# A change to a kernel

A Trainium2 kernel in Tile. Each change is traced through the code before it is run; then its result is given, and at the end why.

## The inputs

From the reference program:

~~~python
D_MODEL = 1024
BATCH = 1
SEQ = 1024
DEPTH = 2
GRID_W = 64
CTX_LEN = 256
Q_BLOCK = 128
ROPE_BASE = 10000.0
LN_EPS = 1e-5
RMS_EPS = 1e-6
DEEPNORM_ALPHA = (2.0 * DEPTH) ** 0.25
DEEPNORM_BETA = (8.0 * DEPTH) ** -0.25
DA_HEADS = 4
DA_QK = 64
DA_V = 128
DA_WIDTH = DA_HEADS * DA_V
DA_SCALE = DA_QK ** -0.5
MLA_HEADS = 8
MLA_Q_RANK = 256
MLA_KV_RANK = 128
MLA_NOPE = 64
MLA_ROPE = 32
MLA_V = 64
MLA_WIDTH = MLA_HEADS * MLA_V
MLA_SCALE = (MLA_NOPE + MLA_ROPE) ** -0.5
ML_HEADS = 4
ML_DH = 128
ML_WIDTH = ML_HEADS * ML_DH
ML_CONV = 5
ML_CHUNK = 128
NA_HEADS = 8
NA_DH = 64
NA_WIDTH = NA_HEADS * NA_DH
NA_ROWS = 8
NA_COLS = 16
NA_SCALE = NA_DH ** -0.5
EVEN_WIDTH = DA_WIDTH + MLA_WIDTH
ODD_WIDTH = ML_WIDTH + NA_WIDTH
EVEN_SPLIT = [DA_HEADS * DA_QK] * 4 + [DA_WIDTH, MLA_Q_RANK, MLA_KV_RANK, MLA_ROPE, EVEN_WIDTH]
ODD_SPLIT = [2 * ML_WIDTH, ML_WIDTH, ML_WIDTH, 4 * ML_HEADS, NA_WIDTH, NA_WIDTH, NA_WIDTH, ODD_WIDTH]
EVEN_IN = sum(EVEN_SPLIT)
def setup_inputs(seed: int = 0) -> dict:
    key = jax.random.key(seed)
    ks = iter(jax.random.split(key, 32))
    def nrm(shape, scale):
        return jax.random.normal(next(ks), shape, F32) * scale
    d = D_MODEL
    return {
        'x': nrm((BATCH, SEQ, d), 1.0),
        'c': nrm((BATCH, d), 1.0),
        'ctx': nrm((BATCH, CTX_LEN, d), 1.0),
        'c_ctx': nrm((d,), 1.0),
        'ada_w': nrm((DEPTH, d, 3 * d), d ** -0.5),
        'ada_b': nrm((DEPTH, 3 * d), 0.02),
        'ln_g': 1.0 + nrm((DEPTH, d), 0.01),
        'ln_b': nrm((DEPTH, d), 0.01),
        'ev_w_in': nrm((N_EVEN, d, EVEN_IN), d ** -0.5),
        'ev_b_in': nrm((N_EVEN, EVEN_IN), 0.01),
        'da_lambda': nrm((N_EVEN, 4, DA_QK), 0.1),
        'da_subln_g': 1.0 + nrm((N_EVEN, DA_V), 0.01),
        'mla_q_norm_g': 1.0 + nrm((N_EVEN, MLA_Q_RANK), 0.01),
        'mla_kv_norm_g': 1.0 + nrm((N_EVEN, MLA_KV_RANK), 0.01),
        'mla_w_uq': nrm((N_EVEN, MLA_Q_RANK, MLA_HEADS * (MLA_NOPE + MLA_ROPE)), MLA_Q_RANK ** -0.5),
        'mla_w_ukv': nrm((N_EVEN, MLA_KV_RANK, MLA_HEADS * (MLA_NOPE + MLA_V)), MLA_KV_RANK ** -0.5),
        'ev_w_out': nrm((N_EVEN, EVEN_WIDTH, d), EVEN_WIDTH ** -0.5 * DEEPNORM_BETA),
        'od_w_in': nrm((N_ODD, d, ODD_IN), d ** -0.5),
        'od_b_in': nrm((N_ODD, ODD_IN), 0.01),
        'ml_conv_w': nrm((N_ODD, ML_CONV, 2 * ML_WIDTH), ML_CONV ** -0.5),
        'ml_conv_b': nrm((N_ODD, 2 * ML_WIDTH), 0.01),
        'ml_f_bias': jnp.linspace(3.0, 6.0, ML_HEADS, dtype=F32) + nrm((N_ODD, 2, ML_HEADS), 0.01),
        'ml_norm_g': 1.0 + nrm((N_ODD, ML_WIDTH), 0.01),
        'na_rpb': nrm((N_ODD, NA_HEADS, 2 * NA_ROWS - 1, 2 * NA_COLS - 1), 0.02),
        'od_w_out': nrm((N_ODD, ODD_WIDTH, d), ODD_WIDTH ** -0.5 * DEEPNORM_BETA),
    }
def setup_inputs(seed=0):
    import zlib
    import numpy as np
    out = dict(_drawn_inputs(seed))
    spreads = {}
    factors = {'ada_b': 6.656,
     'ln_g': 4.048,
     'ln_b': 4.136,
     'ev_b_in': 8.0,
     'da_lambda': 7.164,
     'da_subln_g': 29.278,
     'mla_q_norm_g': 8.0,
     'mla_kv_norm_g': 8.0,
     'mla_w_uq': 4.413,
     'od_b_in': 8.0,
     'ml_conv_w': 4.746,
     'ml_conv_b': 64.0,
     'ml_f_bias': 3.529,
     'ml_norm_g': 64.0,
     'na_rpb': 47.964}
    for name, (base, spread) in spreads.items():
        noise = np.random.default_rng([zlib.crc32(name.encode()), seed]).standard_normal(out[name].shape)
        drawn = base * np.exp(spread * noise) if base else spread * noise
        out[name] = jnp.asarray(drawn.astype(out[name].dtype))
    for name, factor in factors.items():
        out[name] = (out[name] * factor).astype(out[name].dtype)
    return out
~~~

## The kernel

This version passes the check below. Parts that the changes do not touch are left out, as marked.

~~~python
import math
from contextlib import ExitStack
import numpy as np
import concourse.bass as bass
import concourse.tile as tile
from concourse import bass_utils, mybir
from concourse._compat import with_exitstack
F32 = mybir.dt.float32
FR = mybir.dt.float32r
AF = mybir.ActivationFunctionType
ALU = mybir.AluOpType
AX = mybir.AxisListType
PSUM = bass.MemoryType.PSUM
DRAM = bass.MemoryType.DRAM
P = 128
D = 1024
KT = D // P
NLAT = 1024
NCTX = 256
NT = NLAT + NCTX
TILES = NT // P
LT = NLAT // P
TG = [(0, 4), (4, 4), (8, 2)]
QG = [(2 * g, 0 if g < 4 else 8) for g in range(5)]
WC = 264
EVEN_IN = 2976
ODD_IN = 4624
RMS_EPS = 1e-6
LN_EPS = 1e-5
ALPHA = 4.0 ** 0.25
# ... lines 31 to 37 stand in the diff
C_SELB = 258
C_LOW = C_SELB + 256
C_UPP = C_LOW + 128
C_N = C_UPP + 128
def shape_constants():
    cst = np.zeros((P, C_N), np.float32)
    cst[:, C_ID:C_ID + P] = np.eye(P)
    cst[:, C_ONE:C_ONE + P] = 1.0
    for g in range(4):
        for j in range(2):
            cst[32 * g + j, C_SEL + j] = 1.0
            cst[32 * g + j, C_SELB + j * P:C_SELB + (j + 1) * P] = 1.0
    i = np.arange(P)
    cst[:, C_LOW:C_LOW + P] = i[:, None] <= i[None, :]
    cst[:, C_UPP:C_UPP + P] = i[:, None] >= i[None, :]
    def table(dim):
        t = np.arange(NLAT)
        row = (t // 64).astype(np.float32)
        col = (t % 64).astype(np.float32)
        nf = dim // 4
        freqs = (np.float32(10000.0) ** (-np.arange(nf, dtype=np.float32) / np.float32(nf))).astype(np.float32)
        ang = np.concatenate([row[:, None] * freqs, col[:, None] * freqs], axis=-1).astype(np.float32)
        c, s = np.cos(ang), np.sin(ang)
        return np.concatenate([c, c, -s, s], axis=-1).astype(np.float32)
    rope = np.concatenate([table(64), table(32)], axis=-1)
    win = np.zeros((P, 2, 3, 32), np.float32)
    for cq in range(16):
        for ty, (c, c0) in enumerate(((cq, 0), (16 + cq, 8), (48 + cq, 32))):
            cs = min(max(c - 8, 0), 48)
            inside = (np.arange(32) + c0 >= cs) & (np.arange(32) + c0 < cs + 16)
            win[cq * 8:(cq + 1) * 8, 0, ty] = inside
            win[cq * 8:(cq + 1) * 8, 1, ty] = np.where(inside, 0.0, NEG)
    return {"cst": cst, "rope": np.ascontiguousarray(rope), "win": win}
@with_exitstack
def hybrid_kernel(ctx, tc, t, out, dbg=None):
    nc = tc.nc
    V, S, G, T = nc.vector, nc.scalar, nc.gpsimd, nc.tensor
    dma = nc.sync.dma_start
    def space(**kw):
        return tc.tile_pool(reuse_waits="tile", **kw)
    const = ctx.enter_context(space(name="const", bufs=1))
    dram = ctx.enter_context(tc.tile_pool(name="scratch", bufs=1, space=DRAM))
    cst = const.tile([P, C_N], F32, name="cst")
# ... lines 81 to 137 left out
    def ada_load(l, j, pool):
        r = []
        for half in range(2):
# ... lines 141 to 143 left out
            r.append(w)
# ... lines 145 to 177 left out
    def modulated(l, xt, t0, hi, lo, pool, psum):
        n = len(xt) * P
        c = 0 if t0 < LT else 1
        for k in range(KT):
# ... lines 182 to 185 left out
            S.activation(out=h[:, :n], in_=ps[:, :n], func=AF.Identity,
                         scale=mods[l][:, 8 + k, c:c + 1], bias=mods[l][:, k, c:c + 1])
# ... lines 188 to 192 left out
        def tile(self, shape, dt, name):
            return self.pool.tile(shape, dt, name=self.tag, bufs=self.bufs)
    ring = [ctx.enter_context(space(name="wring", bufs=1)), None]
    turn = [0]
    def weights(src, n, scale=1.0):
        src = src if isinstance(src, list) else [src]
        pool = ring[turn[0] % 2]
        turn[0] += 1
        hi = pool.tile([P, KT, WC], FR, name="whi")[:, :, :n]
        lo = pool.tile([P, KT, WC], FR, name="wlo")[:, :, :n]
        for k0 in (0, 4):
# ... lines 204 to 209 left out
            halves(hi[:, k0:k0 + 4], lo[:, k0:k0 + 4], raw, scale)
        return hi, lo
    def staging(n):
        return ring[0].tile([P, 4 * WC], F32, name="raw")[:, :n]
    def halves(hi, lo, raw, scale=1.0, eng=G):
        if scale != 1.0:
            S.activation(out=hi, in_=raw, func=AF.Copy, scale=scale)
            V.scalar_tensor_tensor(out=lo, in0=raw, scalar=scale, in1=hi.bitcast(F32), op0=ALU.mult, op1=ALU.subtract)
            return
        S.copy(out=hi, in_=raw)
        eng.tensor_tensor(out=lo, in0=raw, in1=hi.bitcast(F32), op=ALU.subtract)
    class Ahead:
        def __init__(self, items):
            self.items, self.queue = list(items), []
        def start(self):
            if self.items:
                self.queue.append(self.items.pop(0)())
        def __next__(self):
            if not self.queue:
                self.start()
            self.start()
            return self.queue.pop(0)
    def product(ps, ahi, alo, bhi, blo, nk=KT):
        for k in range(nk):
            T.matmul(ps, ahi(k), bhi(k), start=k == 0, stop=False)
            T.matmul(ps, ahi(k), blo(k), start=False, stop=False)
            T.matmul(ps, alo(k), bhi(k), start=False, stop=k == nk - 1)
    w_in0 = t["ev_w_in"][0]
    evac_turn = [0]
    def evac(out_, in_, share=(1, 1)):
        evac_turn[0] += 1
        if evac_turn[0] % sum(share) < share[0]:
            S.copy(out=out_, in_=in_)
        else:
            V.tensor_copy(out=out_, in_=in_)
    def parts(pool, ps, rows, n, scale=1.0):
        hi = pool.tile([P, 512], FR, name="eh", bufs=2)[0:rows, :n]
        lo = pool.tile([P, 512], FR, name="el", bufs=2)[0:rows, :n]
        S.activation(out=hi, in_=ps, func=AF.Copy, scale=scale)
        V.scalar_tensor_tensor(out=lo, in0=ps, scalar=scale, in1=hi.bitcast(F32), op0=ALU.mult, op1=ALU.subtract)
        return hi.bitcast(F32), lo.bitcast(F32)
    def keys_of(tt):
        k0 = 0 if tt < LT else LT
        return k0, NT - k0 * P
    class Pipeline:
        def __init__(self, order, tails=()):
            self.order, self.tails = order, list(tails)
            self.steps = []
        def push(self, u, st):
            self.steps.append((u, st, {}))
            self.slot(len(self.steps) - 1)
        def slot(self, n):
            for lag, phase in self.order:
                if 0 <= n - lag < len(self.steps):
                    u, st, x = self.steps[n - lag]
                    g = getattr(u, phase)(st, x)
                    if g is not None:
                        self.tails.append(g)
            for g in list(self.tails):
                if next(g, g) is g:
                    self.tails.remove(g)
        def drain(self):
            n = len(self.steps)
            while n < len(self.steps) + max(l for l, _ in self.order) or self.tails:
                self.slot(n)
                n += 1
    class Unit:
        def operands(self, pool):
            self.pool = pool
            o = pool.tile([P, 8, NT], FR, name="o")
            return [[o[:, 2 * i + a, :] for a in range(2)] for i in range(4)]
    class Differential(Unit):
        def __init__(self, h):
            self.h = h
        def load(self, pool):
            h = self.h
            r = slice(64 * (h % 2), 64 * (h % 2) + 64)
            self.q, self.kh, self.kl, _ = self.operands(pool)
            for b in range(2):
                for i in range(2):
                    hb = slice(64 * i, 64 * i + 64)
                    dma(out=self.q[b][hb, :].bitcast(F32), in_=s_qk[b][i][h // 2, r, :])
                    dma(out=self.kh[b][hb, :].bitcast(F32), in_=s_qk[2 + b][0][h // 2, r, :])
                    dma(out=self.kl[b][hb, :].bitcast(F32), in_=s_qk[2 + b][1][h // 2, r, :])
            self.v = self.pool.tile([P, TILES, P], F32, name="v")
            dma(out=self.v, in_=s_v[:, h * P:(h + 1) * P].rearrange("(a p) n -> p a n", p=P))
            self.gate = pool.tile([P, NT], F32, name="gt")
            dma(out=self.gate, in_=s_gate[h])
        def steps(self):
            return list(range(TILES))
        def scores(self, tt, x):
            k0, w = keys_of(tt)
            x["w"], x["p"] = w, []
            for b in range(2):
                s = psb.tile([P, 1536], F32, name="s", bufs=2)
                ql = self.q[b][:, tt * P:(tt + 1) * P]
                for n0, nn in key_cuts(w):
                    ks = slice(k0 * P + n0, k0 * P + n0 + nn)
                    T.matmul(s[:, n0:n0 + nn], ql, self.kh[b][:, ks], start=True, stop=False)
                    T.matmul(s[:, n0:n0 + nn], ql, self.kl[b][:, ks], start=False, stop=True)
                x["p"].append(exponentials(s, highest(s, w), w))
        def exps(self, tt, x):
            pass
        def scale(self, tt, x):
            w, ((p1, z1), (p2, z2)) = x["w"], x["p"]
            if tt == 0:
                self.r1 = at.tile([P, TILES], F32, name="r1", bufs=2)
            V.reciprocal(out=self.r1[:, tt:tt + 1], in_=z1)
            ratio = at.tile([P, 1], F32, name="ratio", bufs=4)
            V.reciprocal(out=ratio, in_=z2)
            V.scalar_tensor_tensor(out=ratio, in0=ratio, scalar=z1, in1=nlam, op0=ALU.mult, op1=ALU.mult)
            V.scalar_tensor_tensor(out=p1[:, :w], in0=p2[:, :w], scalar=ratio, in1=p1[:, :w],
                                   op0=ALU.mult, op1=ALU.add)
        def turn(self, tt, x):
            x["pt"] = transposed(x["p"][0][0], x["w"], (1, 0))
        def back(self, tt, x):
            pt = x["pt"]
            k0, w = keys_of(tt)
            nch = w // P
            if tt == 0:
                self.oo, self.sq = wide("oo"), wide("sq")
            o = ptp.tile([P, 512], F32, name="tp")
            for c in range(nch):
                T.matmul(o[:, :P], self.v[:, k0 + c, :], pt[:, c, :], start=c == 0, stop=c == nch - 1)
            sl = slice(tt * P, (tt + 1) * P)
            S.activation(out=self.sq[:, sl], in_=o[:, :P], func=AF.Square)
            V.tensor_tensor(out=self.oo[:, sl], in0=o[:, :P], in1=self.gate[:, sl], op=ALU.mult)
            return self.finish() if tt == TILES - 1 else None
        def finish(self):
            oo = self.oo
            yield
            ms = ptp.tile([P, 512], F32, name="tp")
            for tt in range(TILES):
                T.matmul(ms[:, tt:tt + 1], self.sq[:, tt * P:(tt + 1) * P], ones[:, 0:1], start=True, stop=True)
            rs = at.tile([P, TILES], F32, name="rs", bufs=2)
            V.scalar_tensor_tensor(out=rs, in0=ms[:, :TILES], scalar=1.0 / P, in1=self.r1, op0=ALU.mult, op1=ALU.mult)
            V.tensor_tensor(out=rs, in0=rs, in1=self.r1, op=ALU.mult)
            V.tensor_scalar(out=rs, in0=rs, scalar1=RMS_EPS, scalar2=None, op0=ALU.add)
            G.tensor_tensor(out=rs, in0=rs, in1=mhalf[:, 0:TILES], op=ALU.pow)
            V.tensor_tensor(out=rs, in0=rs, in1=self.r1, op=ALU.mult)
            yield
            for t0, n in TG:
                dg = at.tile([P, 512], F32, name="dg", bufs=1)
                for i in range(n):
                    G.tensor_scalar(out=dg[:, i * P:(i + 1) * P], in0=ident, scalar1=rs[:, t0 + i:t0 + i + 1],
                                    scalar2=1.0, op0=ALU.mult, op1=ALU.mult)
                yield
                sl = slice(t0 * P, (t0 + n) * P)
                ps = ptp.tile([P, 512], F32, name="tp")
                for i in range(n):
                    T.matmul(ps[:, i * P:(i + 1) * P], ones, dg[:, i * P:(i + 1) * P], start=True, stop=True)
                yy = at.tile([P, 512], F32, name="yy", bufs=2)[:, :n * P]
                V.scalar_tensor_tensor(out=yy, in0=oo[:, sl], scalar=subg, in1=ps[:, :n * P],
                                       op0=ALU.mult, op1=ALU.mult)
                dma(out=s_y[self.h, :, sl], in_=yy)
    class Latent(Unit):
        def __init__(self, p):
            self.p = p
        def load(self, pool):
            p = self.p
            self.qh, self.ql, self.kh, self.kl = [[o[0:96, :] for o in x] for x in self.operands(pool)]
            for a in range(2):
                for i, (q, k) in enumerate(((self.qh, self.kh), (self.ql, self.kl))):
                    dma(out=q[a].bitcast(F32), in_=s_mq[i][2 * p + a])
                    dma(out=k[a][0:64, :].bitcast(F32), in_=s_mk[i][p, 64 * a:64 * a + 64, :])
                    dma(out=k[a][64:96, :].bitcast(F32), in_=s_kr[i])
            self.v = self.pool.tile([P, TILES, P], F32, name="v")
            dma(out=self.v, in_=s_mv[:, p * P:(p + 1) * P].rearrange("(a p) n -> p a n", p=P))
            self.gate = pool.tile([P, NT], F32, name="gt")
            dma(out=self.gate, in_=s_gate[4 + p])
        def steps(self):
            return [(tt, a) for tt in range(TILES) for a in range(2)]
        def scores(self, at_, x):
            tt, a = at_
            k0, w = keys_of(tt)
            qsl = slice(tt * P, (tt + 1) * P)
            s = psb.tile([P, 1536], F32, name="s", bufs=2)
            for n0, nn in key_cuts(w):
                ks = slice(k0 * P + n0, k0 * P + n0 + nn)
                T.matmul(s[:, n0:n0 + nn], self.qh[a][:, qsl], self.kh[a][:, ks], start=True, stop=False)
                T.matmul(s[:, n0:n0 + nn], self.qh[a][:, qsl], self.kl[a][:, ks], start=False, stop=False)
                T.matmul(s[:, n0:n0 + nn], self.ql[a][:, qsl], self.kh[a][:, ks], start=False, stop=True)
            x["w"], x["s"], x["m"] = w, s, highest(s, w)
        def exps(self, at_, x):
            x["p"], x["z"] = exponentials(x["s"], x["m"], x["w"])
        def scale(self, at_, x):
            p, z, w = x["p"], x["z"], x["w"]
            V.reciprocal(out=z, in_=z)
            G.tensor_scalar(out=p[:, :w], in0=p[:, :w], scalar1=z, scalar2=1.0, op0=ALU.mult, op1=ALU.mult)
        def turn(self, at_, x):
            x["pt"] = transposed(x["p"], x["w"], (1, 1))
        def back(self, at_, x):
            tt, a = at_
            pt = x["pt"]
            if a == 0:
                self.pt0 = pt
                return
            k0, w = keys_of(tt)
            nch = w // P
            pts = (self.pt0, pt)
            if tt % 2 == 0:
                self.yy = at.tile([P, 512], F32, name="yy", bufs=2)
            o = ptp.tile([P, 512], F32, name="tp")
            for c in range(nch):
                for b in range(2):
                    T.matmul(o[64 * b:64 * b + 64, :P], self.v[:, k0 + c, b * 64:(b + 1) * 64], pts[b][:, c, :],
                             start=c == 0, stop=c == nch - 1)
            sl = slice(tt * P, (tt + 1) * P)
            V.tensor_tensor(out=self.yy[:, tt % 2 * P:(tt % 2 + 1) * P], in0=o[:, :P], in1=self.gate[:, sl], op=ALU.mult)
            if tt % 2:
                s2 = slice((tt - 1) * P, (tt + 1) * P)
                dma(out=s_y[4 + self.p, :, s2], in_=self.yy[:, :2 * P])
    class Output:
        def __init__(self, l, w_out, tile0):
            self.l, self.w_out, self.parts = l, w_out, []
            self.weights(0, [tile0[:, i * 4096:(i + 1) * 4096].rearrange("p (k n) -> p k n", k=KT) for i in range(2)])
            self.y = [[tile0[:, i * 1024:(i + 1) * 1024].rearrange("p (k n) -> p k n", k=KT) for i in (8, 9)]]
        def weights(self, half, pair):
            wh, wl = pair
            for j in range(2):
                js = slice(j * 256, (j + 1) * 256)
                cs = slice(half * 512 + j * 256, half * 512 + (j + 1) * 256)
                for k0 in (0, 4):
                    raw = staging(1024).rearrange("p (k n) -> p k n", k=4)
                    dma(out=raw, in_=self.w_out[k0 * P:(k0 + 4) * P, cs].rearrange("(k p) n -> p k n", p=P))
                    halves(wh[:, k0:k0 + 4, js], wl[:, k0:k0 + 4, js], raw, eng=V if half else G)
            self.parts.append((wh, wl))
        def load(self, tt):
            yh, yl = self.y[tt % 2]
            raw = staging(1024).rearrange("p (k n) -> p k n", k=KT)
            dma(out=raw, in_=s_y[:, :, tt * P:(tt + 1) * P].rearrange("k p n -> p k n"))
            V.tensor_copy(out=yh, in_=raw)
            G.tensor_tensor(out=yl, in0=raw, in1=yh.bitcast(F32), op=ALU.subtract)
    attn_stack = ctx.enter_context(ExitStack())
    def columns1(c0, n, scale=1.0):
        return lambda: weights(w_in1[:, c0:c0 + n], n, scale)
# ... lines 446 to 451 left out
    with space(name="pa", bufs=1) as pa, space(name="wa", bufs=1) as wa, \
# ... lines 453 to 459 left out
        with space(name="xin", bufs=1, side="right") as xp, space(name="ada", bufs=1, side="right") as ap:
            part = {}
            def load_x(tg):
                r = []
                for i in range(tg[0], tg[0] + tg[1]):
# ... lines 465 to 467 left out
                    r.append(x)
# ... lines 469 to 483 left out
        with space(name="za", bufs=2) as za:
            def rotate(x, cs, sn, n, half, dst):
# ... lines 486 to 491 left out
                dst = a if dst is None else dst
# ... lines 493 to 507 left out
            def conditioning():
# ... lines 509 to 511 left out
                yield
                for i, (l, j) in enumerate(items):
# ... lines 514 to 518 left out
                    elif j % 2:
                        ada_feature(l, part, 4 * j - 4, 8, psa)
                    yield
# ... lines 522 to 535 left out
                yield
# ... lines 537 to 541 left out
            for j in range(6):
                hi, lo = next(w0)
                bias = bias_of(j * 256, 256)
                for t0, n in TG:
                    tr = []
                    if j < 4:
                        tr = [pst.tile([P, 512], F32, name="tr") for _ in range(2)]
# ... lines 549 to 566 left out
                for _ in range(2 if j > 0 else 1):
                    next(cond_pieces, None)
            assert next(cond_pieces, None) is None
            cond.close()
            with space(name="cp", bufs=1, side="right") as cp:
# ... lines 572 to 588 left out
                cz = cp.tile([P, TILES, 416], F32, name="cz")
                ssq = cp.tile([P, TILES, 2], F32, name="ssq")
                for a in range(2):
                    hi, lo = next(w0)
                    bias = bias_of(1536 + a * 208, 208)
                    for tt in range(TILES):
# ... lines 595 to 604 left out
                def compressed(t0, n):
# ... lines 606 to 622 left out
                    for a in range(3):
# ... lines 624 to 628 left out
                        S.activation(out=hi, in_=ps[:, :n * P], func=AF.Copy, scale=g)
# ... lines 630 to 657 left out
                    for i in range(n):
# ... lines 659 to 663 left out
                                    lambda k: uq[0][:, k, a * 384:(a + 1) * 384],
                                    lambda k: uq[1][:, k, a * 384:(a + 1) * 384], 2)
                            S.copy(out=z[:, a * 384:(a + 1) * 384], in_=ps[:, :384])
                        if t0 < LT:
                            zr = z.rearrange("p (n w) -> p n w", w=96)[:, :, 64:96]
                            rotate_heads(zr, t0 + i, 128, 8, 16, zr)
                        ps = pst.tile([P, 512], F32, name="tr")
                        product(ps, lambda k: ck[0][:, isl], lambda k: ck[1][:, isl], lambda k: wv[0], lambda k: wv[1], 1)
                        e = za.tile([P, 512], F32, name="e")
                        evac(e, ps)
                        dma(out=s_mv[(t0 + i) * P:(t0 + i + 1) * P, :], in_=e)
                        if last is not None:
                            turned(*last)
                        last = (i, z)
                    turned(*last)
                def gate(j):
                    hi, lo = next(w0)
                    for a in range(2):
                        f = 2 * j + a
                        for t0, n in TG:
                            sl = slice(t0 * P, (t0 + n) * P)
                            ps = psa.tile([P, 512], F32, name="mm")
                            product(ps[:, :n * P], lambda k: hi[:, k, a * P:(a + 1) * P],
                                    lambda k: lo[:, k, a * P:(a + 1) * P],
                                    lambda k: hhi[:, k, sl], lambda k: hlo[:, k, sl])
                            e = za.tile([P, 512], F32, name="e")
                            S.activation(out=e[:, :n * P], in_=ps[:, :n * P], func=AF.Silu,
                                         bias=vt[0][:, V0["eg"] + f:V0["eg"] + f + 1])
                            dma(out=s_gate[f, :, sl], in_=e[:, :n * P])
                for g, tg in enumerate(TG):
                    compressed(*tg)
                    if g < 2:
                        gate(g)
            gate(2)
            a0 = attn_stack.enter_context(space(name="a0", bufs=1, side="right"))
            units = [Differential(h) for h in range(4)] + [Latent(p) for p in range(4)]
            units[0].load(a0)
            gate(3)
        if dbg is not None:
            dbg("A", dict(v=s_v, gate=s_gate))
    def key_cuts(w):
        return [(n0, min(512, w - n0)) for n0 in range(0, w, 512)]
# ... lines 706 to 719 stand in the diff
        def transposed(p, w, share):
            pt = at.tile([P, TILES, P], F32, name="pt", bufs=4)
            nch = w // P
            for c0 in range(0, nch, 4):
                m = min(4, nch - c0)
                ps = ptp.tile([P, 512], F32, name="tp")
                for c in range(m):
                    T.transpose(ps[:, c * P:(c + 1) * P], p[:, (c0 + c) * P:(c0 + c + 1) * P], ident)
                evac(pt[:, c0:c0 + m, :], ps[:, :m * P].rearrange("p (c q) -> p c q", q=P), share)
            return pt
        def bias_tables():
            rp = nb.tile([120, 64], F32, name="rp")
            G.memset(rp, 0.0)
            dma(out=rp[:, 16:47], in_=t["na_rpb"][0].rearrange("h r w -> (h r) w"))
            dma(out=s_rp, in_=rp)
            win = nb.tile([P, 2, 3, 32], F32, name="win")
            dma(out=win, in_=t["win"])
            neg = nb.tile([P, 384], F32, name="neg")
            G.memset(neg, NEG)
            yield
            sk = nb.tile([P, 15, 48], F32, name="sk")
            for cq in range(16):
                dma(out=sk[cq * 8:(cq + 1) * 8], in_=s_rp.rearrange("(h r) w -> h r w", h=8)[:, :, 15 - cq:63 - cq])
                if cq % 2:
                    yield
            for y in range(6):
                dma(out=s_bt[y], in_=neg.unsqueeze(1).broadcast_to([P, 8, 384]))
                yield
            tb = nb.tile([P, 3, 15, 32], F32, name="tb")
            for ty in range(3):
                V.tensor_tensor(out=tb[:, ty], in0=sk[:, :, 16 - 8 * ty:48 - 8 * ty],
                                in1=win[:, 0, ty].unsqueeze(1).broadcast_to([P, 15, 32]), op=ALU.mult)
                V.tensor_tensor(out=tb[:, ty], in0=tb[:, ty],
                                in1=win[:, 1, ty].unsqueeze(1).broadcast_to([P, 15, 32]), op=ALU.add)
            dma(out=s_tb.rearrange("c h y n -> (c h) y n"), in_=tb.rearrange("p y r w -> p y (r w)"))
            yield
            for hf in range(2):
                for ty in range(3):
                    for rq in range(8):
                        r = 8 * hf + rq
                        rs = min(max(r - 4, 0), 8)
                        k0 = rs - 4 * hf
                        r0 = rs - r + 7
                        dma(out=s_bt[3 * hf + ty, rq * 16:(rq + 1) * 16, :, k0 * 32:(k0 + 8) * 32],
                            in_=s_tb[:, :, ty, r0 * 32:(r0 + 8) * 32])
                        if rq % 2:
                            yield
        line = Pipeline(ORDER0, [bias_tables()])
        manual = attn_stack.enter_context(ExitStack())
        manual.enter_context(tc.manual_schedule(engines={mybir.EngineType.PE}))
        for i, u in enumerate(units):
            for n, st in enumerate(u.steps()):
                line.push(u, st)
                if n == 1 and i + 1 < len(units):
                    units[i + 1].load((a1, a0)[i % 2])
# ... lines 775 to 784 left out
        line.drain()
        manual.close()
        if dbg is not None:
            dbg("B", dict(y=s_y))
    def output(o, ntiles, residual, store, after, ln=None):
        l = o.l
        with space(name=f"po{l}", bufs=1) as po, space(name=f"pso{l}", bufs=1, space=PSUM) as pso:
            mm, tr = Banks(pso, "mm", 4), Banks(pso, "tr", 4)
            if ln is None:
# ... lines 794 to 796 left out
            o.y.append([po.tile([P, KT, P], FR, name=f"y{x}") for x in "hl"])
            gb = [None]
            def begin(tt):
# ... lines 800 to 806 left out
                return r, po.tile([P, 2, 6], F32, name="st", bufs=2), gb[0]
            def half(tt, j, r, st, gb):
# ... lines 809 to 816 left out
                V.bn_stats(out=st[:, j, :], in_=r[:, js])
            def end(tt, r, st, gb):
                mv = po.tile([P, 2], F32, name="mv", bufs=2)
                V.bn_aggr(out=mv, in_=st)
# ... lines 821 to 825 left out
                S.activation(out=r, in_=r, func=AF.Identity, scale=rs, bias=nm)
# ... lines 827 to 831 left out
            for tt in range(2):
                first.append(begin(tt))
# ... lines 834 to 845 left out
    def hidden(tt, r, pool, psum):
        ready.append(r)
# ... lines 848 to 852 left out
    output(out0, TILES,
# ... lines 854 to 856 left out
    if dbg is not None:
# ... lines 858 to 864 left out
    def mlstm(gates, psum):
        col = lambda d, j, h: 64 * d + 4 * j + h
        with space(name="ml", bufs=1, side="right") as ml:
# ... lines 868 to 872 left out
            fx = small("fx", [P, TILES, 2, 4])
            V.tensor_tensor(out=fx, in0=gv[:, :, :, 1, :], in1=fb.unsqueeze(1).broadcast_to([P, TILES, 2, 4]), op=ALU.add)
            na = small("na", [P, TILES, 2, 4])
# ... lines 876 to 904 left out
            at = small("at")
            V.tensor_copy(out=at, in_=ps[:, 0:P])
            cm = small("cm")
            V.tensor_tensor_scan(out=cm[0:64, :], data0=at[0:64, :], data1=at[0:64, :], initial=-3.0e38,
                                 op0=ALU.max, op1=ALU.max)
            tmp = [at, small("dbl0"), small("dbl1")]
            src = at
# ... lines 912 to 953 left out
            S.activation(out=en, in_=en, func=AF.Exp, scale=-1.0)
# ... lines 955 to 960 left out
            for h in range(4):
# ... lines 962 to 965 left out
                ve = small("ve", [P, TILES, 129])
                dma(out=ve[:, :, 0:P], in_=s_vm[:, h * P:(h + 1) * P].rearrange("(a p) n -> p a n", p=P))
                G.memset(ve[:, :, P:129], 1.0)
                ktok = small("ktok", [P, TILES, P])
# ... lines 970 to 990 left out
                for d in range(2):
# ... lines 992 to 997 left out
                    S.activation(out=ew[:, d], in_=ew[:, d], func=AF.Exp, scale=-1.0)
# ... lines 999 to 1002 left out
                for c in range(8):
# ... lines 1004 to 1012 left out
                    for d in range(2):
# ... lines 1014 to 1016 left out
                        S.activation(out=nd[:, d, jj[d] - 2, :], in_=pi[:, d * 129:(d + 1) * 129], func=AF.Copy,
                                     scale=wc[:, cc:cc + 1])
# ... lines 1019 to 1028 left out
                for c in range(8):
# ... lines 1030 to 1034 left out
                    st = small("st", [P, 6], 2)
                    V.bn_stats(out=st, in_=hh[:, c, :])
                    V.bn_aggr(out=mv[:, c, :], in_=st)
# ... lines 1038 to 1042 left out
                for half in range(2):
# ... lines 1044 to 1048 left out
                    S.activation(out=ho, in_=ps, func=AF.Copy, scale=vt[1][:, ng:ng + 1])
# ... lines 1050 to 1060 left out
    h1.append([hp.tile([P, KT, 512], FR, name=f"h{i}") for i in range(2)])
# ... lines 1062 to 1078 left out
    with space(name="hidc", bufs=1, side="right") as hq, space(name="zt", bufs=2, side="right") as zt, \
            space(name="pse", bufs=1, space=PSUM) as pse0:
        psa, psq = Banks(pse0, "mm", 4), Banks(pse0, "ml", 4)
        h1.append([hq.tile([P, KT, 2 * P], FR, name=f"h{i}c") for i in range(2)])
        def bias_of(c0, n, b, at=0):
            dma(out=b[:, at:at + n], in_=t["od_b_in"][0:1, c0:c0 + n].broadcast_to([P, n]))
        gates = zt.tile([P, TILES, 16], F32, name="gates", bufs=1)
        for a in range(2):
            w = next(w1)
# ... lines 1088 to 1093 left out
            for tt in range(TILES):
                if a == 0 and tt == 0:
                    with space(name="xin1", bufs=6, side="right") as xp:
                        for t0, n in TG[1:]:
                            xs = []
                            for i in range(n):
                                x = xp.tile([P, D], F32, name="xt")
                                dma(out=x, in_=s_x1[(t0 + i) * P:(t0 + i + 1) * P, :])
                                xs.append(x)
# ... lines 1103 to 1114 left out
        with space(name="cv", bufs=1, side="right") as cv:
            for j in range(4):
                w = next(w1)
# ... lines 1118 to 1140 left out
        if dbg is not None:
            dbg("D", dict(mk=s_kq[1], mv=s_vm, mq=s_kq[0][:, :, 0:NLAT]))
        mlstm(gates, psq)
        for key, dst in (("qn", s_qn), ("kn", s_kn)):
            for j in range(2):
                w = next(w1)
# ... lines 1147 to 1164 left out
        for j in range(2):
            w = next(w1)
            bb = zt.tile([P, WC], F32, name="bb")
            bias_of(3088 + j * 256, 256, bb)
            for tt in range(TILES):
# ... lines 1170 to 1175 left out
        for j in range(2):
            w = next(w1)
# ... lines 1178 to 1184 left out
        if dbg is not None:
# ... lines 1186 to 1188 left out
    with space(name="nf", bufs=1, side="right") as nf, space(name="psf", bufs=1, space=PSUM) as psf:
        ptp, pmm = Banks(psf, "tp", 2), Banks(psf, "mm", 2)
        def gated():
            for key in ("o", "g"):
                for j in range(2):
                    w = next(w1)
                    for a in range(2):
                        f = 2 * j + a
                        nb_ = nbias[:, f:f + 1] if key == "o" else nbias[:, 4 + f:5 + f]
                        for t0, n in TG[:2]:
# ... lines 1199 to 1204 left out
                            for k in range(KT):
# ... lines 1206 to 1208 left out
                                yield
                            e = zd.tile([P, 512], F32, name="e")
                            S.activation(out=e, in_=ps, func=AF.Exp, scale=-1.0, bias=nb_)
# ... lines 1212 to 1220 left out
        class Neighbours:
# ... lines 1222 to 1249 left out
            def steps(self):
                return [(g, hf) for g in range(4) for hf in range(2)]
            def scores(self, st, x):
                g, hf = st
# ... lines 1254 to 1264 left out
                V.tensor_tensor_reduce(out=pr[:, 0:384], in0=s[:, 0:384], in1=self.bias[:, 3 * hf + (0, 1, 1, 2)[g], :],
                                       scale=1.0, scalar=-3.0e38, op0=ALU.add, op1=ALU.max, accum_out=mx[:, 0:1])
                V.tensor_reduce(out=mx[:, 1:2], in_=s[:, 512:768], axis=AX.X, op=ALU.max)
                nm = nf.tile([P, 1], F32, name="nnm", bufs=4)
                V.tensor_reduce(out=nm, in_=mx, axis=AX.X, op=ALU.max, negate=True)
                z = nf.tile([P, 2], F32, name="nz", bufs=4)
                S.activation(out=pr[:, 0:384], in_=pr[:, 0:384], func=AF.Exp, bias=nm, accum_out=z[:, 0:1])
                S.activation(out=pr[:, 384:640], in_=s[:, 512:768], func=AF.Exp, bias=nm, accum_out=z[:, 1:2])
                rz = nf.tile([P, 1], F32, name="nrz", bufs=4)
                V.tensor_tensor(out=rz, in0=z[:, 0:1], in1=z[:, 1:2], op=ALU.add)
                V.reciprocal(out=rz, in_=rz)
                G.tensor_scalar(out=pr, in0=pr, scalar1=rz, scalar2=1.0, op0=ALU.mult, op1=ALU.mult)
                x["p"] = pr
            def turn(self, st, x):
                pr = x["p"]
                if st[1] == 0:
                    self.p0 = pr
                    return None
                src = [(y, c) for y in (self.p0, pr) for c in range(5)]
                pt = nf.tile([P, 10, P], F32, name="npt", bufs=2)
                for i0 in range(0, 10, 4):
                    m = min(4, 10 - i0)
                    ps = ptp.tile([P, 512], F32, name="tp")
                    for i in range(m):
                        pc, c = src[i0 + i]
                        T.transpose(ps[:, i * P:(i + 1) * P], pc[:, c * P:(c + 1) * P], ident)
                    evac(pt[:, i0:i0 + m, :], ps[:, :m * P].rearrange("p (c q) -> p c q", q=P))
                x["pt"] = pt
            def back(self, st, x):
                g, hf = st
                if hf == 0:
                    return None
                pt = x["pt"]
                a = self.h % 2
                if g == 0 and a == 0:
                    self.shared["y"] = nf.tile([P, NLAT], F32, name="nyy", bufs=1)
                yy = self.shared["y"]
                ws = slice(64 * a, 64 * a + 64)
                o = ptp.tile([P, 512], F32, name="tp")
                for c in range(5):
                    for b in range(2):
                        lhs = self.v[:, g, b + c, ws] if c < 3 else self.x[:, c - 3, ws]
                        T.matmul(o[64 * b:64 * b + 64, :P], lhs, pt[:, 5 * b + c, :], start=c == 0, stop=c == 4)
                for b in range(2):
                    V.tensor_tensor(out=cells(yy, b, g)[ws], in0=o[64 * b:64 * b + 64, :P].rearrange("p (r c) -> p r c", c=16),
                                    in1=cells(self.gate, b, g)[ws], op=ALU.mult)
                if g == 3:
                    p = self.h // 2
                    dma(out=s_y[4 + p, ws, 0:NLAT], in_=yy[ws, :])
                return None
        line = Pipeline([(0, "scores"), (2, "back"), (1, "turn")])
        filler = gated()
        units = [Neighbours(h) for h in range(8)]
        units[0].load()
        out1 = None
        for i, u in enumerate(units):
            for n, st in enumerate(u.steps()):
                if n == 1 and i + 1 < len(units):
                    units[i + 1].load()
                for _ in range(3):
                    if next(filler, 0) == 0 and out1 is None:
                        left.close()
                        hidden_stack.close()
                        pw = ctx.enter_context(space(name="pw", bufs=1))
                        out1 = Output(1, t["od_w_out"][0],
                                      pw.tile([P, 8, NT], FR, name="o").rearrange("p a n -> p (a n)"))
                line.push(u, st)
        line.drain()
        out1.load(0)
        if dbg is not None:
            dbg("F", dict(y1=s_y[:, :, 0:NLAT]))
    output(out1, LT, lambda tt: s_x1[tt * P:(tt + 1) * P, :], lambda tt: out[tt * P:(tt + 1) * P, :], lambda *a: None)
_NAMES = ['x', 'c', 'ctx', 'c_ctx', 'ada_w', 'ada_b', 'ln_g', 'ln_b', 'ev_w_in', 'ev_b_in', 'da_lambda', 'da_subln_g',
          'mla_q_norm_g', 'mla_kv_norm_g', 'mla_w_uq', 'mla_w_ukv', 'ev_w_out', 'od_w_in', 'od_b_in', 'ml_conv_w',
          'ml_conv_b', 'ml_f_bias', 'ml_norm_g', 'na_rpb', 'od_w_out']
def kernel(**inputs):
    import concourse.bacc as bacc
    nc = bacc.Bacc("TRN2", target_bir_lowering=False, num_devices=1)
    arrays, aps = {}, {}
    given = {name: np.ascontiguousarray(inputs[name]) for name in _NAMES}
    given.update(shape_constants())
    for name, a in given.items():
        arrays[f"in_{name}_dram"] = a
        aps[name] = nc.dram_tensor(f"in_{name}_dram", a.shape, mybir.dt.from_np(a.dtype), kind="ExternalInput").ap()
    out = nc.dram_tensor("out_0_dram", (NLAT, D), F32, kind="ExternalOutput").ap()
    with tile.TileContext(nc, schedule_with_timeline_sim=True) as tc:
        hybrid_kernel(tc, aps, out)
    r = bass_utils.run_bass_kernel_spmd(nc, [arrays], core_ids=[0])
    return r.results[0]["out_0_dram"].reshape(1, NLAT, D)
~~~

## The check

Each version is built for the chip and then run in the instruction-level simulator with its race detector on. The run must end, and the outputs must be finite and agree with the reference within bounds. A version can fail by a data race, a semaphore race, a deadlock, NaN or inf, wrong values, a read of memory that it has not written, or a refusal by the build. The simulator fills memory that was never written with NaN and refuses most reads of bytes that still belong to an earlier tile. Tile gives a tile its slot at its first write; tiles of one tag take their slots in the order in which the code first writes them, while other ready work may be reordered; a deadlock over slots is found when the kernel is built.

## Change 1, to the kernel above

~~~diff
--- before.py
+++ after.py
@@ -31,7 +31,7 @@
 MLA_SCALE = 96.0 ** -0.5
 DA_SCALE = 0.125
 NEG = -1.0e30
-ORDER0 = [(0, "scores"), (1, "scale"), (3, "back"), (2, "turn"), (0, "exps")]
+ORDER0 = [(0, "scores"), (1, "scale"), (4, "back"), (3, "turn"), (0, "exps")]
 C_ID = 0
 C_ONE = 128
 C_SEL = 256
@@ -706,14 +706,14 @@
     with space(name="a1", bufs=1, side="right") as a1, space(name="at", bufs=1, side="right") as at, \
             space(name="nb", bufs=1) as nb, space(name="pst", bufs=1, space=PSUM) as psb:
         ptp = Banks(psb, "tp", 2)
-        def wide(name, bufs=2):
+        def wide(name, bufs=1):
             return at.tile([P, NT], F32, name=name, bufs=bufs)
         def highest(s, w):
             nm = at.tile([P, 1], F32, name="nm", bufs=4)
             V.tensor_reduce(out=nm, in_=s[:, :w], axis=AX.X, op=ALU.max, negate=True)
             return nm
         def exponentials(s, nm, w):
-            p = wide("p", 4)
+            p = wide("p", 5)
             z = at.tile([P, 1], F32, name="zs", bufs=6)
             S.activation(out=p[:, :w], in_=s[:, :w], func=AF.Exp, bias=nm, accum_out=z)
             return p, z
~~~

### Trace

1. The hunks.
   - `ORDER0`: the lag of `back` goes 3 to 4 and of `turn` 2 to 3. This touches the lifetimes of `p` and `pt` and the PE order.
   - `wide`: the default `bufs` goes 2 to 1. Callers relying on it are `wide("oo")` and `wide("sq")` in `Differential.back`.
   - `exponentials`: tag `p` goes 4 to 5 slots.

2. Space. One wide tile is 1280 x 4 = 5120 B per partition. `p` adds 5120, and `oo` and `sq` each give back 5120, so the net is -5120 B. PSUM is unchanged: `s` takes 2 x 3 banks and `tp` 2, which makes 8. This closes.

3. Lag order. In slot n the phases run `scores(n)`, `scale(n-1)`, `back(n-4)`, `turn(n-3)`, `exps(n)`. `turn(n-3)` sets `x["pt"]` in slot n and `back(n-3)` reads it in slot n+1. For step 0, `turn` is in slot 3 and `back` in slot 4. `drain` runs up to `max(l)` = 4 extra slots, so the last `back` is reached. `pt` still lives one slot, plus `self.pt0` for `Latent`, within 4 buffers. Closed by `x["pt"] = transposed(...)` preceding `pt = x["pt"]`.

4. Do five `p` slots suffice in `Differential`? At `scores(n)` the live ones are p1(n-3), p1(n-2), p1(n-1) and p2(n-1): four. p1(n) takes the fifth. p2(n) needs one back: `scale(n-1)` is the last reader of p2(n-1) and needs no later PE work, since its inputs are the exponentials of step n-1. Drawing from any free slot, p2(n) takes that one, and `turn(n-3)` in the same slot frees p1(n-3). Under strict rotation, p2(n) would wait for p1(n-2), freed only in slot n+1. That case would be a fault too, but the printed lines do not settle which applies, so nothing rests on it. `zs` with 6 slots holds two steps' pairs and is released in `scale`, so it closes.

5. `Latent` makes one `p` per step, emitted in `exps` after `turn(n-3)`: n-2, n-1 and n are live, three of five. Fine.

6. `oo` and `sq` with one slot: does the old unit finish before the new one writes? Unit 0 has steps 0 to 9. `back` for tt = 9 comes in slot 13 and returns `finish()`, which in that slot's tail loop runs only to the first `yield`.
   - Slot 14: unit 1's `back` with tt = 0 calls `wide("oo"), wide("sq")`. Then the tail runs the `ms` matmuls on the old `sq`.
   - Slot 15: the tail makes `dg` of group 0.
   - Slot 16: `yy` of group 0 reads old `oo`, then `dg` of group 1.
   - Slot 17: `yy` of group 1, then `dg` of group 2.
   - Slot 18: `yy` of group 2, the last read of old `oo` (`in0=oo[:, sl]`).

   So the new `oo`, first written by `V.tensor_tensor(out=self.oo[:, sl], in0=o[:, :P], ...)` of slot 14, cannot have its slot until the reads of slot 18 are done.

7. Could that be only a delay? PE is under `tc.manual_schedule(engines={mybir.EngineType.PE})`, so its work stays in code order. The last `yy` needs the `ones` x `dg` matmuls of slot 18.
   - Slot 14: `back` fills an `o` from tag `tp`. Its reader into the new `oo` waits, so this `tp` bank stays held. `turn` and `ms` can use the other bank in succession.
   - Slot 15: `back` for tt = 1 fills a second `o`. Its product also goes to the new `oo` and waits, so both banks of `Banks(psb, "tp", 2)` are held.
   - Slot 15, `turn`: `ps = ptp.tile([P, 512], F32, name="tp")` needs a third bank for `T.transpose`. PE stops there.

   The `dg` product matmuls of slots 16 to 18 lie behind it on PE. They never run, the old `oo` is never released, and the `V` writes never free a bank. The cycle is closed: transpose, `tp` bank, new `oo`, old `oo`'s reads, PE matmuls behind the transpose.

8. Could freedom on other engines open it? Reordering V, S or G does not produce the `ps` that `yy` reads. That `ps` also draws on tag `tp`, so moving it ahead of step 7's transpose would violate the PE order. With 2 slots the new `oo` had its own memory, so the V product freed each `o` immediately.

9. `sq` alone: the slot-14 `S.activation(out=self.sq[:, sl], ...)` waits for the `ms` matmuls of the same slot's tail. Those come after a `turn` that can run through the second bank, so `sq` only delays. The fault lies in `oo`.

10. Weighing. Space, the `pt` handoff and `Latent` hold. The `p` count holds if slots come from a free pool. The single `oo` slot gives a wait cycle between unit 0 and unit 1 on every schedule, whatever the `p` allocation does. It concerns slots, so it is expected to be met while the kernel is being built, before any value is computed. The forecast is a deadlock.

Verdict before the run: it deadlocks (chance of passing: 3 in 100).

### Result

The version deadlocked.

~~~text
DeadlockException: Deadlock detected!
Tile raw_10047 (needed by I-10048, InstDMACopy from kernel.py::434) is waiting for a slot of tag 'raw' (without tag= or offset=, a tile's tag is its name) of pool 'wring' (bufs=1); all of that tag's slots are held by raw_10043.
Tile o_6292 (needed by I-6293, InstDMACopy from kernel.py::291) is waiting for a slot of tag 'o' (without tag= or offset=, a tile's tag is its name) of pool 'a1' (bufs=1); all of that tag's slots are held by o_5107.
Tile v_6305 (needed by I-6306, InstDMACopy from kernel.py::295) is waiting for a slot of tag 'v' (without tag= or offset=, a tile's tag is its name) of pool 'a1' (bufs=1); all of that tag's slots are held by v_5120.
Tile gt_6307 (needed by I-6308, InstDMACopy from kernel.py::297) is waiting for a slot of tag 'gt' (without tag= or offset=, a tile's tag is its name) of pool 'a1' (bufs=1); all of that tag's slots are held by gt_5122.
Tile o_6918 (needed by I-6919, InstDMACopy from kernel.py::373) is waiting for a slot of tag 'o' (without tag= or offset=, a tile's tag is its name) of pool 'a0' (bufs=1); all of that tag's slots are held by o_5663.
Tile v_6931 (needed by I-6932, InstDMACopy from kernel.py::377) is waiting for a slot of tag 'v' (without tag= or offset=, a tile's tag is its name) of pool 'a0' (bufs=1); all of that tag's slots are held by v_5676.
Tile gt_6933 (needed by I-6934, InstDMACopy from kernel.py::379) is waiting for a slot of tag 'gt' (without tag= or offset=, a tile's tag is its name) of pool 'a0' (bufs=1); all of that tag's slots are held by gt_5678.
Tile oo_5801 (needed by I-5815, InstTensorTensor from kernel.py::336) is waiting for a slot of tag 'oo' (without tag= or offset=, a tile's tag is its name) of pool 'at' (bufs=1); all of that tag's slots are held by oo_5232.
[cut]
~~~

## Trying a fix

Steps 6 and 7 found this fault: oo_5801, needed by I-5815 at line 336, waits for the single slot held by oo_5232. The o, v and gt waits of a1 and a0 and the raw wait likely follow; the list is cut. Only oo needs its second slot back.

~~~diff
--- before.py
+++ after.py
@@ -328,5 +328,5 @@
             nch = w // P
             if tt == 0:
-                self.oo, self.sq = wide("oo"), wide("sq")
+                self.oo, self.sq = wide("oo", 2), wide("sq")
             o = ptp.tile([P, 512], F32, name="tp")
             for c in range(nch):
~~~

The new oo gets its own memory in slot 14, so its products free the tp banks. The single sq makes one o bank wait for ms, but turn and ms can pass through the other. Wide slots total 5 + 2 + 1 = 8, as in the passing kernel's 4 + 2 + 2, so space holds. The remaining risk is how p and tp slots are drawn beside the longer lag, or left-out lines; a pass is likely. Chance of passing: 88 in 100.

The patched version passed the check.

The run confirms that a second `oo` slot clears the deadlock with the lags of 4 and 3, five `p` slots and a single `sq` kept; the patched version was not run on a chip. The patch cures the fault. It gives up the saved `oo` slot, so the change's net space saving of 5120 B per partition is gone. The single `sq` still delays a new unit's first write. No other printed place needs mending.

## Why change 1 failed

The deciding rule comes from the builder's behaviour and the code: a slot returns only after its tile's last reader, and under `tc.manual_schedule` PE keeps code order. A wait is therefore harmless only if the work up to that last read can go on without what the waiting write holds. Before the change, the default of two slots in `wide` gave each new unit its own `oo`, so its products never waited for the deferred reads of `finish()`.

On a chip. The build stops while the instructions are being ordered, so no program exists and nothing reaches a chip.

The trace in hindsight. The forecast was right, and steps 6 and 7 decided it. The printed part of the message shows the wait for `oo`; the wait for a `tp` bank is read from the code.

Step 4 left open whether `p` slots rotate strictly. The passing run settles it. The patched version keeps five `p` slots and the longer lags. Under strict rotation p2(n) would wait for p1(n-2), whose `turn` lies on PE behind the scores of slot n+1. Those scores need the `s` bank that the exponentials into p2(n) release. That would be a deadlock too, and none came. Step 9 also holds: the single `sq` slot stayed in and the run ended.

To carry over. When a change cuts a tag's slots, compare the old tile's last read, including reads in a deferred generator such as `finish()`, with the first write of the tile that must take its slot. If that write comes first in the code, check whether the writes that wait for the slot hold slots or PSUM banks without which the work up to that last read cannot go on.
